# A change to a kernel

A Trainium2 kernel in raw Bass. Each change is traced through the code before it is run; then its result is given, and at the end why.

## The inputs

From the reference program:

~~~python
D_MODEL = 1024
BATCH = 1
SEQ = 512
DEPTH = 2
HEAD_DIM_ATTN = 64
N_HEADS_SB = 8
N_HEADS_DIL = 8
WIDTH_SB = N_HEADS_SB * HEAD_DIM_ATTN
WIDTH_DIL = N_HEADS_DIL * HEAD_DIM_ATTN
ATTN_WIDTH = WIDTH_SB + WIDTH_DIL
DIL_CONFIGS = ((128, 1), (512, 4), (2048, 16))
Q_BLOCK = 128
NUM_BUCKETS = 32
MAX_DISTANCE = 2048
N_HEADS_MLSTM = 8
HEAD_DIM_MLSTM = D_MODEL // N_HEADS_MLSTM
MLSTM_WIDTH = N_HEADS_MLSTM * HEAD_DIM_MLSTM
MLSTM_CHUNK = 128
CONV_WIDTH = 4
FORGET_BIAS_LO = 3.0
FORGET_BIAS_HI = 6.0
D_FF = 2816
N_EVEN = (DEPTH + 1) // 2
N_ODD = DEPTH // 2
EPS = 1e-6
RMS_EPS = 1e-6
LN_EPS = 1e-5
MIX_WIDTH = D_MODEL
POOL_WIDTH = MIX_WIDTH // 2
POOL_WINDOWS = (2, 4, 8, 16)
POOL_GROUPS = len(POOL_WINDOWS)
POOL_GROUP_DIM = POOL_WIDTH // POOL_GROUPS
SSM_WIDTH = MIX_WIDTH - POOL_WIDTH
SSM_GROUP_DIM = 16
SSM_GROUPS = SSM_WIDTH // SSM_GROUP_DIM
SSM_STATE = 64
DT_MIN = 0.001
DT_MAX = 0.1
CONV_CHANNELS = D_MODEL
CONV_KERNEL = 31
N_EVEN_2 = (DEPTH + 1) // 2
def setup_inputs(seed=0):
    out = dict(first_inputs(seed))
    for name, value in second_inputs(seed + 1).items():
        if name != "x":
            out[name + "_2"] = value
    return out
def setup_inputs(seed=0):
    import zlib
    import numpy as np
    out = dict(_drawn_inputs(seed))
    spreads = {}
    factors = {'mlstm_head_g': 21.919,
     'even_norm_2': 3.741,
     'pool_scale_2': 7.115,
     'ssm_log_dt_2': 41.688,
     'ssm_a_re_2': 64.0,
     'ssm_a_im_2': 37.752,
     'ssm_b_re_2': 55.376,
     'ssm_b_im_2': 50.432,
     'ssm_c_re_2': 54.648,
     'ssm_c_im_2': 51.72,
     'odd_norm_2': 4.361,
     'conv_b_2': 22.722,
     'conv_ln_g_2': 18.569,
     'conv_ln_b_2': 51.012}
    for name, (base, spread) in spreads.items():
        noise = np.random.default_rng([zlib.crc32(name.encode()), seed]).standard_normal(out[name].shape)
        drawn = base * np.exp(spread * noise) if base else spread * noise
        out[name] = jnp.asarray(drawn.astype(out[name].dtype))
    for name, factor in factors.items():
        out[name] = (out[name] * factor).astype(out[name].dtype)
    return out
~~~

## The kernel

This version passes the check below. Parts that the changes do not touch are left out, as marked.

~~~python
from contextlib import ExitStack
import numpy as np
import concourse.bass as bass
from concourse import mybir
F32 = mybir.dt.float32
F32R = mybir.dt.float32r
ALU = mybir.AluOpType
ACT = mybir.ActivationFunctionType
AX = mybir.AxisListType
P = 128
T = 512
D = 1024
KD = D // P
# ... lines 14 to 24 left out
PAD = CONV_K - 1
# ... lines 26 to 87 left out
C_ID, C_TRI, C_ONE, C_INV = 0, P, 2 * P, 3 * P
C_STACK = C_INV + 64
NCONST = C_STACK + ROWS_TAP
ODD, _of = [], {"v": 0, "g": 0, "z": 0}
for _kind in "vgvgvgvgzvgvgzvgvgzzzzzz":
    ODD.append((_kind, _of[_kind]))
    _of[_kind] += 1
GATE_AT = {c: b for b, (kind, c) in enumerate(ODD) if kind == "g"}
# ... lines 96 to 99 left out
def build(nc, x_in, weights, vecs, consts, rel_bias, buckets, w_gates, pool_w, bst, cst, scratch, turn, out):
    ctx = ExitStack()
    with ctx:
# ... lines 103 to 120 left out
        sq = chunks(xs[:, 0:4096])
# ... lines 122 to 149 left out
        ones = cst_sb[:, C_ONE:C_ONE + P]
# ... lines 151 to 182 left out
        gpad = region(0, KD * (T + PAD)).rearrange("p (a n) -> p a n", n=T + PAD)
        cc = chunks(region(4608, KD * T))
        zz = chunks(region(8704, KD * T))
        banks = ctx.enter_context(nc.psum_tensor("banks", [P, 8, T], F32))
# ... lines 187 to 209 left out
        squares = sem("squares")
# ... lines 211 to 321 left out
        o_cen = sem("o_cen")
# ... lines 323 to 325 left out
        o_sum = sem("o_sum")
        o_total = sem("o_total")
# ... lines 328 to 510 left out
        def other(u):
# ... lines 512 to 518 left out
        def attention_tensor(pe):
            q_of, k_of = (lambda u, o=o: qkT[head(u), o + u // 2, :] for o in (0, 4))
            qd_of, kd_of = (lambda u, o=o: qkT[head(other(u)), o + u // 2, :] for o in (8, 12))
# ... lines 522 to 580 left out
            def both_values(u):
# ... lines 582 to 586 left out
                for kb in range(4):
                    mine = pe.matmul(banks[head(u), 6, P * kb:T], va[:, kb, 64 * u:64 * u + 64], packed(wk[u % 2], kb),
                                     start=(kb == 0), stop=(kb == 3), skip_group_check=True)
                    d = other(u)
# ... lines 591 to 664 left out
        def attention_vector(dve):
# ... lines 666 to 673 left out
            def add_bias(u, j):
# ... lines 675 to 679 left out
                dve.tensor_tensor(ssb[qb][:, 0:n], score_place(j), strip[:, other(u), T - n:T],
# ... lines 681 to 751 left out
        def mlstm_tensor(pe):
# ... lines 753 to 765 left out
            def numerators(u):
# ... lines 767 to 775 left out
                for qb in range(4):
                    for kb in range(qb + 1):
                        last = pe.matmul(banks[:, 6, qb:qb + 1], packed(pm[u % 3], kb)[:, P * (qb - kb):P * (qb - kb + 1)],
                                         ones[:, 0:1], start=(qb == 0), stop=(qb == 3 and kb == 3), skip_group_check=True)
                last.then_inc(m_nd, 1)
            def squares_m(u):
                pe.wait_ge(m_sqr, u + 1)
                for s in range(4):
                    last = pe.matmul(banks[:, 6, 4 + s:5 + s], num_sq[u % 2][:, P * s:P * (s + 1)], ones[:, 0:1],
                                     start=False, stop=(s == 3), skip_group_check=True)
                last.then_inc(m_ss, 1)
            def spread_rs(u):
                if u:
                    pe.wait_ge(m_fin, u)
                for s in range(4):
                    pe.wait_ge(m_rec, 4 * u + s + 1)
                    last = pe.matmul(ps_n[:, P * s:P * (s + 1)], ones, diag_m[u % 2][:, P * s:P * (s + 1)], start=True,
# ... lines 793 to 809 left out
        def mlstm_scalar(act):
# ... lines 811 to 851 left out
            def square_of(u):
# ... lines 853 to 855 left out
                act.activation(num_sq[u % 2], banks[:, 4 + u % 2, :], ACT.Square).then_inc(m_sqr, 1)
# ... lines 857 to 1230 left out
        def squares_between(act, n, section):
            act.activation(unused(), inv_d, ACT.Sqrt)
            for c in range(KD + 1):
                if c:
                    act.wait_ge(tiles_freed, FREE0 + TILE[section] + c)
                    act.activation(hf[:, c - 1, :], x[:, c - 1, :], ACT.Square).then_inc(x_squared, 1)
# ... lines 1237 to 1331 left out
                dve.wait_ge(tiles_freed, FREE0 + TILE["even.glu"] + 2 * b + 2)
                tt(hf[:, 4 + b, :], hf[:, 4 + b, :], zin[:, 4 + b, :], ALU.mult).then_inc(t_ready, 1)
            residual(dve, "even.out", "odd.pre")
        def even_load(pool):
            for dst, src in ((b_raw[0], bst[0]), (b_raw[1], bst[1]), (c_raw[0], cst[0]), (c_raw[1], cst[1])):
                pool.dma_start(dst, src).then_inc(e_loaded, 16)
            pool.iota(iota_t, [[STEP, NCH]], base=0, channel_multiplier=0,
                      allow_small_or_imprecise_dtypes=True).then_inc(iota_ready, 1)
        def even_pool(pool):
            for s in range(1, 4):
                low_part(pool, "even.in", s)
            pool.memset(toep_f, 0.0)
            pool.tensor_copy(by_tile(dec_f), gain[:, DECAY:DECAY + NSTATE_T].unsqueeze(2)
                             .to_broadcast([P, NSTATE_T, NCH])).then_inc(decay_set, 1)
            pool.wait_ge(decay_set, 1)
            pool.memset(by_tile(dec_f)[:, :, 0:1], 0.0).then_inc(decay_set, 1)
            with pool.Fori(1, 4) as i:
                for s in range(4):
                    low_part(pool, "even.in", s, 4 * i)
            for c in range(4):
                pool.wait_ge(hi_ready, SPLIT["glu"] + c + 1)
                pool.tensor_tensor(y_lo[:, c, :], uin[:, c, :], y_hi_f[:, c, :], ALU.subtract).then_inc(xn_ready, 1)
            low_parts(pool, "even.glu")
            split_low(pool, "even.y")
            low_parts(pool, "even.out")
        def turn_u(sp):
            for b in range(4):
                sp.wait_ge(tiles_freed, FREE0 + TILE["even.in"] + b + 1)
                sp.dma_start(turn[0, P * b:P * (b + 1), :], uin[:, b, :]).then_inc(u_out, 16)
            sp.wait_ge(u_out, 64)
            for s in range(STEP):
                sp.dma_start(by_tile(ut_f)[CH * s:CH * (s + 1), :, :],
                             turn[0, :, NCH * s:NCH * (s + 1)].rearrange("(t c) n -> c t n", c=CH)
                             ).then_inc(u_in, 16)
        def turn_y(act):
            act.wait_ge(y_out, 64)
            for j in range(4):
                act.dma_start(by_tile(y_back)[CH * j:CH * (j + 1), :, :],
                              turn[1, :, NCH * j:NCH * (j + 1)].rearrange("(bl c) n -> c bl n", c=CH)
                              ).then_inc(y_in, 16)
        sig_o = chunks(region(12800, KD * T))
        total = region(16896, T)
        tap_acc = sig_o
        taps = [[region(17408 + T * (TAPS_POOL * q + j), T) for j in range(TAPS_POOL)] for q in range(2)]
        pe_sum = [rstd[:, :], acc[:, :]]
        LONG = T + 4
        moved = [buf.rearrange("p (q n) -> p q n", n=LONG) for buf in (region(21504, 4 * LONG), hf_f[:, 0:4 * LONG])]
        tap_mat = [hf_f[:, 4 * LONG + 512 * q:4 * LONG + 512 * (q + 1)].rearrange("p (s n) -> p s n", n=ROWS_TAP)
                   for q in range(2)]
        def conv_weight(c, tap):
            col = VEC["conv_w"] + CONV_K * c + tap
            return vec[:, col:col + 1]
        def conv_bank(c):
            return banks[:, 4 + c % 2, :]
        WIDE = LONG + 3
        def parked(c):
            return bass.AP(tensor=scratch.tensor, offset=scratch.offset + P * WIDE * c, ap=[[WIDE, P], [1, WIDE]])
        def park(sp, c):
            sp.wait_ge(g_mul, c + 1)
            sp.dma_start(parked(c), gpad[:, c, 0:WIDE]).then_inc(g_parked, 16)
        def shifted(sp, c):
            sp.wait_ge(g_parked, 16 * (c + 1))
            if c >= 2:
                sp.wait_ge(pe_taps, c - 1)
            for j in range(4):
                sp.dma_start(moved[c % 2][ROWS_TAP * j:ROWS_TAP * (j + 1), :, :],
                             parked(c)[:, j:j + LONG].rearrange("(q c) n -> c q n", c=ROWS_TAP)
                             ).then_inc(g_moved[c % 2], 16)
        def odd_in_tensor(pe, first_three):
            def conv_taps(c):
                pe.wait_ge(g_moved[c % 2], 64 * (c // 2 + 1))
                pe.wait_ge(tap_weights, c // 2 + 1)
                if c >= 2:
                    pe.wait_ge(pe_kept, c - 1)
                for a in range(TAPS_PE // 4):
                    for q in range(4):
                        last = pe.matmul(banks[ROWS_TAP * q:ROWS_TAP * (q + 1), 6 + c % 2, :],
                                         tap_mat[c // 2 % 2][:, 8 * (c % 2) + 2 * q + a, :],
                                         moved[c % 2][:, q, 4 * a:4 * a + T], start=(a == 0), stop=(a == 1),
                                         tile_position=(0, ROWS_TAP * q))
# ... lines 1412 to 1417 stand in the diff
                block_mm(pe, lin[b % 4], b % 4, xh, xl)
                for c in range(KD):
                    if b == GATE_AT[c] + (3 if c else 4):
# ... lines 1421 to 1431 stand in the diff
            act.wait_ge(o_v, 1)
            def tap_products(c):
                act.wait_ge(g_mul, c + 1)
                if c >= 2:
                    act.wait_ge(tap_sum[c % 2], TAPS_POOL * (c // 2) - 1)
                for j in range(TAPS_POOL):
                    tap = CONV_K - TAPS_POOL + j
                    act.activation(taps[c % 2][j], gpad[:, c, tap:tap + T], ACT.Copy,
                                   scale=conv_weight(c, tap)).then_inc(tap_prod, 1)
            def keep_pe_sum(c):
                act.wait_ge(pe_taps, c + 1)
                if c >= 2:
                    act.wait_ge(tap_sum[c % 2], TAPS_POOL * (c // 2))
                bias = VEC["conv_b"] + c
                act.activation(pe_sum[c % 2], banks[:, 6 + c % 2, :], ACT.Identity,
                               bias=vec[:, bias:bias + 1]).then_inc(pe_kept, 1)
            for b, (kind, c) in enumerate(ODD):
                if b:
                    high_part(act, "odd.in", b % 4, b - b % 4)
                for other in range(KD):
                    if b == GATE_AT[other] + 1:
# ... lines 1453 to 1458 stand in the diff
                    act.activation(sig_o[:, c, :], lin[b % 4], ACT.Sigmoid).then_inc(tiles_freed, 2)
# ... lines 1460 to 1468 stand in the diff
            for c in range(KD + 1):
                if c < KD:
                    act.wait_ge(o_n, c + 1)
                    b = VEC["ln_b"] + c
                    act.activation(cc[:, c, :], cc[:, c, :], ACT.Silu, bias=vec[:, b:b + 1]).then_inc(o_s, 1)
                if c:
                    act.wait_ge(t_ready, TNO["odd.y"] + c)
                    act.activation(xh[:, c - 1, :], hf[:, c - 1, :], ACT.Copy).then_inc(hi_ready, 1)
            squares_between(act, 1, "odd.out")
        def odd_vector(dve):
            ts, tt, stt = dve.tensor_scalar, dve.tensor_tensor, dve.scalar_tensor_tensor
            dve.memset(gpad[:, :, 0:PAD], 0.0).then_inc(o_v, 1)
            dve.wait_ge(o_v, 1)
            done = [0, 0]
            half = (TAPS_DVE + 1) // 2
            def tap_step(c, n):
                s, tap = c % 2, TAPS_PE + n
                if n == TAPS_DVE:
                    dve.wait_ge(o_tap[s], done[s])
                    dve.wait_ge(tap_sum[s], TAPS_POOL * (c // 2 + 1))
                    tt(cc[:, c, :], conv_bank(c), tap_acc[:, c, :], ALU.add).then_inc(o_conv, 1)
                    return
                g = gpad[:, c, tap:tap + T]
                if n == 0:
                    dve.wait_ge(g_mul, c + 1)
                    if c >= 2:
                        dve.wait_ge(o_conv, c - 1)
                    ins = ts(conv_bank(c), g, conv_weight(c, tap), None, ALU.mult)
                else:
                    dve.wait_ge(o_tap[s], done[s])
                    ins = stt(conv_bank(c), g, conv_weight(c, tap), conv_bank(c), ALU.mult, ALU.add)
                ins.then_inc(o_tap[s], 1)
                done[s] += 1
            for c in range(KD + 1):
                for n in range(half):
                    if c > 0:
                        tap_step(c - 1, half + n)
                    if c < KD:
                        tap_step(c, n)
            dve.wait_ge(o_sum, 1)
            for c in range(KD):
                stt(cc[:, c, :], banks[:, 6, :], -1.0 / D, cc[:, c, :], ALU.mult, ALU.add).then_inc(o_cen, 1)
            event = EVENT["odd.ln"]
            rate_vector(dve, event, rate_post, diag_post)
            dve.wait_ge(spread, event + 1)
            for c in range(KD + 1):
                if c < KD:
                    b = VEC["ln_g"] + c
                    dve.wait_ge(squares, c + 1)
                    stt(cc[:, c, :], cc[:, c, :], vec[:, b:b + 1], banks[:, 7, :], ALU.mult, ALU.mult).then_inc(o_n, 1)
                if c:
                    dve.wait_ge(o_s, c)
                    tt(hf[:, c - 1, :], cc[:, c - 1, :], zz[:, c - 1, :], ALU.mult).then_inc(t_ready, 1)
            residual(dve, "odd.out", "final")
        sums = [banks[:, 6, 0:4], banks[:, 5, 0:4], banks[:, 5, 4:8]]
        kept = [cols[:, 20:24], cols[:, 24:28]]
        S0, SG, SP = (8, 15), (9, 14), (10, 13)
        TOTAL = (12, 11, 7)
        def col_sum(pe, dst, chunk, first, last):
            for s in range(4):
                mm = pe.matmul(dst[:, s:s + 1], chunk[:, P * s:P * (s + 1)], inv_d, start=(first and s == 0),
                               stop=last, skip_group_check=True)
            return mm
        def spread_rate(pe, event, diag, bank):
            for s in range(4):
                pe.wait_ge(diag_ready, 4 * event + s + 1)
                last = pe.matmul(banks[:, bank, P * s:P * (s + 1)], ones, diag[:, P * s:P * (s + 1)], start=True,
                                 stop=True, skip_group_check=True)
            last.then_inc(spread, 1)
        def branch_tensor(pe, name):
            p = POSTS.index(name)
            buf = gauge if name.startswith("ffn") else gauge_mix
            event = EVENT[name + ".post"]
            pe.wait_ge(acc_ready, ADDED[name] + 18)
            col_sum(pe, sums[0], buf[:, TOTAL[0], :], True, False)
            pe.wait_ge(branch_sq, 24 * p + 22)
            col_sum(pe, sums[0], buf[:, S0[1], :], False, True).then_inc(cols_summed, 1)
            col_sum(pe, sums[1], buf[:, TOTAL[1], :], True, False)
            spread_rate(pe, event, diag_post, 7)
            col_sum(pe, sums[2], buf[:, TOTAL[2], :], False, False)
            pe.wait_ge(branch_sq, 24 * p + 23)
            col_sum(pe, sums[1], buf[:, SG[1], :], False, True)
            pe.wait_ge(tiles_freed, FREE0 + TILE[name + (".dn" if name.startswith("ffn") else ".out")] + KD)
            col_sum(pe, sums[2], buf[:, SP[1], :], False, True).then_inc(cols_summed, 1)
        def square_tensor(pe, name):
# ... lines 1554 to 1556 left out
            mm = col_sum(pe, sums[0], acc, True, whole)
            if not whole:
                pe.wait_ge(x_squared, 16 if name == "odd.pre" else 24)
                mm = col_sum(pe, sums[0], hf[:, KD - 1, :], False, True)
            mm.then_inc(cols_summed, 1)
# ... lines 1562 to 1574 left out
        def block_mm(pe, dst, q, hi, lo, n=KD, k0=0, total=KD):
            for k in range(n):
                last = product3(pe, dst, q, k, hi[:, k0 + k, :], lo[:, k0 + k, :], k0 + k == 0,
                                k0 + k == total - 1)
# ... lines 1579 to 1581 left out
        def _(sp):
# ... lines 1583 to 1608 left out
            for b in range(len(ODD)):
                some([BLK["odd.in"] + b])
                if b >= 5 and ODD[b - 5][0] == "g":
                    shifted(sp, ODD[b - 5][1])
                if b >= 4 and ODD[b - 4][0] == "g":
                    park(sp, ODD[b - 4][1])
# ... lines 1615 to 1620 left out
        def _(pe):
# ... lines 1622 to 1667 left out
            def ffn(name, idx):
# ... lines 1669 to 1685 left out
                with pe.Fori(0, 2) as i:
                    for m in range(4):
                        pe.wait_ge(tiles_freed, FREE0 + TILE[dn_] + 4 * i + m - 3)
                        k0 = 0
                        for j, n in enumerate(DN):
# ... lines 1691 to 1693 left out
                            block_mm(pe, lin[m], (3 * m + j) % 4, hh, hl, n=n, k0=k0, total=KF)
# ... lines 1695 to 1729 left out
        def _(act):
            def branch_out(name):
# ... lines 1732 to 1738 left out
                for m in range(KD):
# ... lines 1740 to 1747 left out
                    act.activation(buf[:, S0[m % 2], :], lin[m % 4], ACT.Square).then_inc(branch_sq, 1)
                    act.activation(buf[:, SG[m % 2], :], lin[m % 4], ACT.Square, scale=g).then_inc(branch_sq, 1)
                    if last:
                        act.wait_ge(cols_summed, EVENT[name + ".post"] + 1)
                        root_scalar(act, EVENT[name + ".post"], sums[0])
# ... lines 1753 to 1778 left out
            def ffn(name, idx):
# ... lines 1780 to 1786 left out
                if idx == 0:
                    for c in range(KD):
                        act.activation(gauge0[:, c, :], x[:, c, :], ACT.Square).then_inc(x_squared, 1)
# ... lines 1790 to 1836 left out
            root_scalar(act, EVENT["odd.pre"], sums[0])
# ... lines 1838 to 1840 left out
            root_scalar(act, EVENT["final"], sums[0])
        @block.vector
        def _(dve):
# ... lines 1844 to 1849 left out
            def post(name):
# ... lines 1851 to 1857 left out
                for m in range(KD):
# ... lines 1859 to 1865 left out
                    if 1 <= m < KD - 1:
                        dve.wait_ge(tiles_freed, FREE0 + TILE[section] + m + 1)
                        for w, slots in enumerate((S0, SG, SP)):
                            if m > 1:
                                dve.wait_ge(acc_ready, ADDED[name] + 3 * (m - 2) + w + 1)
                            total = buf[:, TOTAL[w], :]
                            dve.tensor_tensor(total, buf[:, slots[0], :] if m == 1 else total, buf[:, slots[m % 2], :],
# ... lines 1873 to 1922 left out
            def ffn(name, idx):
                gu = name + ".gu"
                event = EVENT[name + ".pre"]
                if idx == 0:
# ... lines 1927 to 1929 left out
                    dve.tensor_copy(x_sq, sums[0]).then_inc(fresh_ready, 1)
# ... lines 1931 to 1971 left out
        def _(pool):
# ... lines 1973 to 2011 left out
            def gated(b, c):
                pool.wait_ge(tiles_freed, FREE0 + TILE["odd.in"] + b + 1)
                pool.tensor_tensor(gpad[:, c, PAD:PAD + T], gpad[:, c, PAD:PAD + T], sig_o[:, c, :],
# ... lines 2015 to 2031 left out
            def add_total(c):
                pool.wait_ge(o_conv, c + 1)
                if c > 1:
                    pool.wait_ge(o_total, c - 1)
                pool.tensor_tensor(total, cc[:, 0, :] if c == 1 else total, cc[:, c, :], ALU.add).then_inc(o_total, 1)
# ... lines 2037 to 2041 left out
            for b, (kind, c) in enumerate(ODD):
# ... lines 2043 to 2046 left out
                for other in range(KD):
                    if b == GATE_AT[other] + 1:
                        add_tap(other, 1)
                        add_tap(other, 2)
                    if b == GATE_AT[other] + 2:
                        add_tap(other, 3)
                    if b == GATE_AT[other] + (4 if other else 5):
                        add_pe_sum(other)
# ... lines 2055 to 2076 left out
def constants():
# ... lines 2078 to 2080 left out
    c[:, C_TRI:C_TRI + P] = -np.tril(np.ones((P, P)))
# ... lines 2082 to 2086 left out
def kernel(**inputs):
# ... lines 2088 to 2128 left out
    w8.append(w[[8 * "vgz".index(kind) + c for kind, c in ODD]])
# ... lines 2130 to 2172 left out
~~~

## The check

Each version is built for the chip and then run in the instruction-level simulator with its race detector on. The run must end, and the outputs must be finite and agree with the reference within bounds. A version can fail by a data race, a semaphore race, a deadlock, NaN or inf, wrong values, a read of memory that it has not written, or a refusal by the build. The simulator fills memory that was never written with NaN and refuses most reads of bytes that still belong to an earlier tile. The race detector takes semaphore waits and drains, with what follows from them, as order. Queue order serves between TensorE's matmuls and transposes, except in the row-tile case below; on another engine it does not order a compute instruction's write after an earlier compute instruction's read, whatever the distance. It also counts as data races, when nothing orders them, two engines on one PSUM bank and 32-partition quadrant, reads included; two matmuls from different row tiles of one tiling mode into one bank and quadrant; and two Pool instructions in which different Q7 cores both read or both write the same 16 partitions, the cores being counted from each operand's start partition. A wait on an engine's compute instruction covers its earlier compute instructions. Most reads of SBUF or PSUM bytes last written under another tensor's name are refused, padding included.

## Change 1, to the kernel above

~~~diff
--- before.py
+++ after.py
@@ -1412,6 +1412,9 @@
                 last.then_inc(pe_taps, 1)
             first_three("odd.in", "odd")
             for b in range(3, len(ODD)):
+                if b == len(ODD) - 1:
+                    pe.wait_ge(o_total, KD - 1)
+                    pe.matmul(banks[:, 6, :], ones, total, start=True, stop=True).then_inc(o_sum, 1)
                 pe.wait_ge(w_split, BLK["odd.in"] + b + 1)
                 if b >= 4:
                     pe.wait_ge(tiles_freed, FREE0 + TILE["odd.in"] + b - 3)
@@ -1421,11 +1424,9 @@
                         conv_taps(c)
         def odd_tensor(pe):
             event = EVENT["odd.ln"]
-            pe.wait_ge(o_total, KD - 1)
-            pe.matmul(banks[:, 6, :], ones, total, start=True, stop=True).then_inc(o_sum, 1)
             for c in range(KD):
                 pe.wait_ge(squares, c + 1)
-                mm = col_sum(pe, sums[1], sq[:, c, :], c == 0, c == KD - 1)
+                mm = col_sum(pe, sums[1], gpad[:, c, 0:T], c == 0, c == KD - 1)
             mm.then_inc(cols_summed, 1)
             spread_rate(pe, event, diag_post, 7)
         def odd_scalar(act):
@@ -1453,6 +1454,10 @@
                         tap_products(other)
                     if b == GATE_AT[other] + (4 if other else 5):
                         keep_pe_sum(other)
+                if b == len(ODD) - 1:
+                    for other in range(KD):
+                        act.wait_ge(o_cen, other + 1)
+                        act.activation(gpad[:, other, 0:T], cc[:, other, :], ACT.Square).then_inc(squares, 1)
                 act.wait_ge(blocks_done, BLK["odd.in"] + b + 1)
                 if kind == "g":
                     act.activation(gpad[:, c, PAD:PAD + T], lin[(b - 1) % 4], ACT.Copy)
@@ -1460,9 +1465,6 @@
                 if kind == "z":
                     act.activation(zz[:, c, :], lin[b % 4], ACT.Silu).then_inc(tiles_freed, 1)
             act.activation(unused(), inv_d, ACT.Sqrt)
-            for c in range(KD):
-                act.wait_ge(o_cen, c + 1)
-                act.activation(sq[:, c, :], cc[:, c, :], ACT.Square).then_inc(squares, 1)
             act.wait_ge(cols_summed, EVENT["odd.ln"] + 1)
             act.activation(root, sums[1], ACT.Sqrt, bias=eps[:, 1:2]).then_inc(root_ready, 1)
             act.activation(unused(), inv_d, ACT.Silu)
~~~

### Trace

1. The diff, hunk by hunk.
 - PE, odd.in loop: at b == 23 (`len(ODD) - 1`) a wait `o_total >= 7` and the matmul of `ones` by `total` into bank 6, incrementing `o_sum`, are inserted before block 23.
 - `odd_tensor`: the same wait and matmul are removed. The column sums read `gpad[:, c, 0:T]` instead of `sq[:, c, :]` and write `sums[1]` (bank 5).
 - `odd_scalar` loop: at b == 23, before the wait on `blocks_done`, eight waits on `o_cen` and eight Squares from `cc` into `gpad[:, other, 0:T]`, incrementing `squares`.
 - `odd_scalar` after the loop: the old eight Squares into `sq` are removed.

2. Indices. The string has 24 letters. `GATE_AT` is {0:1, 1:3, 2:5, 3:7, 4:10, 5:12, 6:15, 7:17}. Block 23 is z7, so `kind == "z"` there. The last `conv_taps` on PE is c=7 at b = 17+3 = 20. The last `keep_pe_sum` on ACT is c=7 at b = 21. The last `add_pe_sum` on Pool is also at b = 21. All come earlier in program order than iteration 23.

3. Can PE stall for ever on `o_total >= 7` before block 23? Seven increments are c=1..7 in `add_total`, and c=7 waits `o_conv >= 8`. DVE gives that eighth increment in `tap_step(7, TAPS_DVE)` after `tap_sum[1] >= TAPS_POOL * 4`. Pool's sums for c=7 need ACT's tap products and `pe_kept`. ACT's `keep_pe_sum(7)` is in iteration 21 and needs `pe_taps >= 8`, which PE gives after block 20. ACT reaches iteration 21 after `blocks_done` for blocks up to 20. PE reaches block 22 with `tiles_freed` through b−3 = 19. None of these needs block 23.

4. Pool's call site of `add_total` is in left-out lines. Could it sit behind something that needs block 23? The weight low part for block 23 precedes block 23 in any case. A low part for odd.out presumably needs ACT's high part of that section. In the old code ACT waited `o_cen` before leaving `odd_scalar`, so `add_total(7)` could not depend on an ACT step after it. A dependence on `blocks_done` of block 23 alone stays unseen; no printed line shows one, and `add_total` itself waits only for `o_conv` and `o_total`.

5. Can ACT stall at iteration 23? It waits `o_cen >= 1..8`. DVE gives them after `dve.wait_ge(o_sum, 1)`, met by the PE matmul placed before block 23. That matmul needs `total` only. ACT's `high_part` for block 23 comes in iteration 20, ahead of the new waits, so PE's `w_split` wait for block 23 is not held by them either. PE's `tiles_freed` wait for b=23 is for blocks through 20, freed by ACT in iteration 20. DVE does no per-block work in this section; after `o_sum` its eight centrings need only bank 6 and `cc`. The cycle suspicion closes.

6. Bank 6 as target of the moved matmul. Earlier users: `conv_taps(c)` for even c writes it and `keep_pe_sum(c)` reads it on ACT. The last is c=6, ACT iteration 19. Its `pe_kept` increment leads to Pool's sum, to `tap_sum[0]`, to DVE's `o_conv` 7, to `o_total`, which PE waits for. PE's own earlier writes there are ordered by queue, and both the conv matmuls (`tile_position=(0, 32q)`) and this one start at row 0. `start=True` clears the bits of the bank on the quadrants that the matmul writes, as the Trainium skill's PSUM page says, here all four, and no accumulation group is open in bank 6: the taps of c=6 ended with `stop=(a == 1)`.

7. Does block 23 now collide with DVE's reading of bank 6? Block 23 writes `lin[3]`. While the odd.in blocks run, DVE works in banks 4 and 5 (`conv_bank`) and ACT reads 6 and 7, in the passing code, so `lin` must lie in banks 0 to 3, otherwise the race detector would have flagged the overlap. DVE's `stt(cc..., banks[:, 6, :], ...)` then shares no bank with block 23. A PSUM collision does not arise here.

8. `total` read earlier. Pool writes it at c=7 last; `o_total >= 7` orders the read. It occupies 16896 to 17408 and no printed line writes that between the new and old places.

9. Why `gpad` rather than `sq`: `sq` lies in `xs`, and block 23 still reads `xh`, `xl`. Whatever `xs` holds, the new place is `region(0, 8*542)`, ending at 4336, below `cc` at 4608, `zz` at 8704 and `sig_o` at 12800. The written slice is 512 of 542 columns of one chunk, so chunk c+1 is untouched.

10. Who still reads or writes `gpad` when ACT squares into it?
 - DVE tap reads: ACT waits `o_cen`, a later DVE instruction, which covers its earlier ones. DVE's memset of the pad is covered too.
 - ACT's own `tap_products` reads `gpad[:, c, tap:tap + T]`, and queue order does not order a write after a read on ACT. The chain is `tap_prod`, Pool's `add_tap`, `tap_sum`, DVE's `tap_sum` wait for each c, then `o_cen`. For c=7 this is `tap_sum[1] >= TAPS_POOL * 4`. The printed Pool part calls `add_tap(other, 1..3)` after the products it consumes; its waits are left out but the DVE sum is only valid with them.
 - Pool's `gated` product: `g_mul >= c + 1` is waited by DVE in `tap_step(c, 0)`.
 - The park DMA reads columns 0 to 518 of chunk c. SP waits `g_parked >= 16 * (c + 1)`, with c=7 needing the full 128, before `shifted`; PE waits `g_moved` (64*4 = 256 for c=7), gives `pe_taps`, ACT and Pool follow, then `o_conv`. The full completion counts cover every DMA read, as the Trainium skill's DMA page requires for shared counts.
 All readers are before the overwrite.

11. The new read of `gpad` by PE: `pe.wait_ge(squares, c + 1)` with ACT's c-th Square filling exactly 0:T. All 512 columns are written, so neither the zero pad nor old gate data enters the sum. The operand is stationary `chunk[:, P * s:P * (s + 1)]`, 128 columns with unit step. `region` also supplies `total`, a PE operand beside `ones`; the type is of a legal kind. The region is one tensor with the same name as before.

12. Bank 5 as `sums[1]`: DVE's last use is `conv_bank(7)` in the final add, before `o_cen`; PE waits `squares`, after `o_cen`. The first column sum clears with `start`. DVE may still be centring from bank 6 while PE sums into bank 5: different banks. `spread_rate` in bank 7 comes after `diag_ready`, itself after the root; `keep_pe_sum(7)` is long done.

13. `cc` values: ACT squares `cc[c]` after its centring. DVE's later in-place scaling waits `squares >= c + 1`, so it neither races nor changes the squared value. Semaphore `squares` still ends at 8, `o_sum` at 1, each with one incrementing engine.

14. What did the old order protect? DVE's product reads `zz[:, 7, :]`, written by ACT at iteration 23. DVE waits `o_s`, which ACT gives after that Silu, so it is covered. ACT's rewrite of `xh` comes after ACT's wait for block 23. Pool's low half of the product follows `t_ready`, hence `o_s`, hence the same wait. `hf` was used for `moved` and `tap_mat`; PE's reads of those ended with `pe_taps` 8, which DVE's chain covers.

15. Later reuse of the `gpad` bytes: PE's reads end in `cols_summed`, which ACT waits for before the root; DVE waits `spread`, after it. Writers that follow on those engines are ordered. A DMA into that region would be in left-out lines; none is printed.

16. Weighing: the riskiest access is ACT's Square into `gpad` over bytes that tap products, DVE taps and the park DMA read; it closes through `act.wait_ge(o_cen, other + 1)` with DVE's waits on `tap_sum` and the DMA chain through `g_moved`. The second risk is a cycle at block 23, closed because `high_part` precedes the waits and `o_sum` precedes the block. The remaining doubt is Pool's unseen placement of `add_total`. The forecast is a pass.

Verdict before the run: it passes the check (chance of passing: 88 in 100).

### Result

The version passed the check. It also gave the right result on a Trainium2 chip.

## Why change 1 passed

A near version failed with a data race:

~~~text
RaceCondition: Single-core race (core 0)
WRITE(xs_sb_52) without proper synchronization with prior op READ(xh_sb_50) which is PE instruction #10317, but this WRITE is only synchronized with PE instructions through #10315.
Prior Instruction I-6687 :  PE Matmult out=[dt.float32@banks_set+1536:[[4096, 128], [1, 512]]] in=[dt.float32r@xh_sb_50_set:[[4096, 128], [1, 512]], dt.float32r@wl_sb_59_set+3072:[[4096, 128], [1, 128]]] start_tensor_calc=False stop_tensor_calc=False tile_size=(128, 128) tile_position=(0, 0) 
[cut]
~~~

From that version to this one:

~~~diff
--- before.py
+++ after.py
@@ -1427,5 +1427,5 @@
             for c in range(KD):
                 pe.wait_ge(squares, c + 1)
-                mm = col_sum(pe, sums[1], sq[:, c, :], c == 0, c == KD - 1)
+                mm = col_sum(pe, sums[1], gpad[:, c, 0:T], c == 0, c == KD - 1)
             mm.then_inc(cols_summed, 1)
             spread_rate(pe, event, diag_post, 7)
@@ -1458,5 +1458,5 @@
                     for other in range(KD):
                         act.wait_ge(o_cen, other + 1)
-                        act.activation(sq[:, other, :], cc[:, other, :], ACT.Square).then_inc(squares, 1)
+                        act.activation(gpad[:, other, 0:T], cc[:, other, :], ACT.Square).then_inc(squares, 1)
                 act.wait_ge(blocks_done, BLK["odd.in"] + b + 1)
                 if kind == "g":
~~~

The easiest place to break was the storage for the early Squares. At b == 23 the Scalar engine now squares after `act.wait_ge(o_cen, other + 1)` but before `act.wait_ge(blocks_done, BLK["odd.in"] + b + 1)`. `o_cen` reaches back through `o_sum` only to the `ones` by `total` matmul, which TensorE issues before block 23. The near version wrote `sq[:, other, :]`, which is cut from `xs`. Its message reports a write of `xs_sb_52` against PE #10317, a read of `xh_sb_50`, with synchronization only through #10315. Its output at offset 1536 is the fourth bank, which fits `lin[3]` of block 23; the reader is likely that block's product. So `xs` and `xh` share bytes. In the earlier kernel the Squares came after the loop, behind the wait on the last block.

Here `act.activation(gpad[:, other, 0:T], cc[:, other, :], ACT.Square)` avoids those bytes. The readers of `gpad` precede the write: vector taps through `o_cen` itself, which a later instruction of the same engine gives, Pool's `gated` product through `g_mul`, tap products through `dve.wait_ge(tap_sum[s], TAPS_POOL * (c // 2 + 1))`, the park DMA through `g_parked`, `g_moved` and `pe_taps`. TensorE reads the same slice after `pe.wait_ge(squares, c + 1)`. The message supplies the deciding rule: a write must be synchronized with the prior read.

The trace in hindsight. The forecast was right. Step 9 found that block 23 still reads `xh` and `xl`, though it left open what `xs` holds; the near version's message supplies the shared bytes. Step 10 decided the case by closing the readers of `gpad`. Step 5 is false in "for blocks through 20, freed by ACT in iteration 20": the wait is for a count of b - 3 = 20, so blocks 0 to 19, freed by iteration 19. The conclusion stands. Step 4 rested on the left-out call of `add_total`, step 10 on the left-out waits of `add_tap`, step 15 on left-out later writers; the pass settles these for the simulator. Step 7 inferred that `lin` avoids banks 4 to 7; for `lin[3]` the message's offset fits it.

To carry over. When a write is moved ahead of the wait on the last matmul block, check whether its destination shares bytes with that block's operands under another name, and trace how far the remaining wait reaches on TensorE's queue.
